# A change to a kernel

A Trainium2 kernel in raw Bass. Each change is traced through the code before it is run; then its result is given, and at the end why.

## The inputs

From the reference program:

~~~python
D_MODEL = 1024
BATCH = 1
SEQ = 256
DEPTH = 1
DEC_BATCH = 1
DEC_SEQ = 1024
PAST_LEN = 128
N_ATTN_HEADS = 8
N_KV_HEADS = 2
ATTN_HEAD_DIM = 64
WINDOW = 128
ATTN_BLOCK = 128
ROPE_THETA = 10000.0
N_GLA_HEADS = 4
GLA_KEY_DIM = 64
GLA_VALUE_DIM = 128
GLA_GATE_RANK = 16
GLA_GATE_NORMALIZER = 16.0
GLA_CHUNK = 64
D_FF = 2816
EPS = 1e-6
ATTN_Q = N_ATTN_HEADS * ATTN_HEAD_DIM
ATTN_KV = N_KV_HEADS * ATTN_HEAD_DIM
GLA_QK = N_GLA_HEADS * GLA_KEY_DIM
GLA_V = N_GLA_HEADS * GLA_VALUE_DIM
MIX_WIDTH = ATTN_Q + GLA_V
IN_SPLIT_OFFSETS = [ATTN_Q, ATTN_Q + ATTN_KV, ATTN_Q + 2 * ATTN_KV, ATTN_Q + 2 * ATTN_KV + GLA_QK, ATTN_Q + 2 * ATTN_KV + 2 * GLA_QK, ATTN_Q + 2 * ATTN_KV + 2 * GLA_QK + GLA_V, ATTN_Q + 2 * ATTN_KV + 2 * GLA_QK + 2 * GLA_V, ATTN_Q + 2 * ATTN_KV + 2 * GLA_QK + 2 * GLA_V + GLA_GATE_RANK]
IN_PROJ_WIDTH = ATTN_Q + 2 * ATTN_KV + 2 * GLA_QK + 2 * GLA_V + 2 * GLA_GATE_RANK
kernel_name = 'hymba_swa_gla_macaron_encoder'
def setup_inputs(seed: int = 0) -> dict:
    key = jax.random.key(seed)
    ks = jax.random.split(key, 24)
    f32 = jnp.float32
    def w(k, shape, fan_in):
        return jax.random.normal(k, shape, f32) * (fan_in ** -0.5)
    def gain(k, shape):
        return 1.0 + 0.01 * jax.random.normal(k, shape, f32)
    return {
        'x_prompt': jax.random.normal(ks[0], (BATCH, SEQ, D_MODEL), f32),
        'x_sample': jax.random.normal(ks[1], (DEC_BATCH, DEC_SEQ, D_MODEL), f32),
        'norm_ffn1': gain(ks[2], (DEPTH, D_MODEL)),
        'w_ffn1_gate': w(ks[3], (DEPTH, D_MODEL, D_FF), D_MODEL),
        'w_ffn1_up': w(ks[4], (DEPTH, D_MODEL, D_FF), D_MODEL),
        'w_ffn1_down': w(ks[5], (DEPTH, D_FF, D_MODEL), D_FF),
        'norm_mix': gain(ks[6], (DEPTH, D_MODEL)),
        'w_in': w(ks[7], (DEPTH, D_MODEL, IN_PROJ_WIDTH), D_MODEL),
        'attn_sink': 0.5 * jax.random.normal(ks[8], (DEPTH, N_ATTN_HEADS), f32),
        'w_gla_decay_fwd': w(ks[9], (DEPTH, GLA_GATE_RANK, GLA_QK), GLA_GATE_RANK),
        'b_gla_decay_fwd': 0.1 * jax.random.normal(ks[10], (DEPTH, GLA_QK), f32),
        'w_gla_decay_bwd': w(ks[11], (DEPTH, GLA_GATE_RANK, GLA_QK), GLA_GATE_RANK),
        'b_gla_decay_bwd': 0.1 * jax.random.normal(ks[12], (DEPTH, GLA_QK), f32),
        'gla_out_norm': gain(ks[13], (DEPTH, GLA_VALUE_DIM)),
        'w_out': w(ks[14], (DEPTH, MIX_WIDTH, D_MODEL), MIX_WIDTH),
        'norm_ffn2': gain(ks[15], (DEPTH, D_MODEL)),
        'w_ffn2_gate': w(ks[16], (DEPTH, D_MODEL, D_FF), D_MODEL),
        'w_ffn2_up': w(ks[17], (DEPTH, D_MODEL, D_FF), D_MODEL),
        'w_ffn2_down': w(ks[18], (DEPTH, D_FF, D_MODEL), D_FF),
        'norm_final': gain(ks[19], (D_MODEL,)),
    }
def setup_inputs(seed=0):
    import zlib
    import numpy as np
    out = dict(_drawn_inputs(seed))
    spreads = {}
    factors = {'norm_ffn1': 8.0,
     'norm_mix': 6.739,
     'attn_sink': 8.0,
     'b_gla_decay_fwd': 4.622,
     'b_gla_decay_bwd': 4.784,
     'gla_out_norm': 8.0,
     'norm_ffn2': 8.0,
     'norm_final': 5.676}
    for name, (base, spread) in spreads.items():
        noise = np.random.default_rng([zlib.crc32(name.encode()), seed]).standard_normal(out[name].shape)
        drawn = base * np.exp(spread * noise) if base else spread * noise
        out[name] = __import__('jax').numpy.asarray(drawn.astype(out[name].dtype))
    for name, factor in factors.items():
        out[name] = (out[name] * factor).astype(out[name].dtype)
    return out
~~~

## The kernel

This version passes the check below. Parts that the changes do not touch are left out, as marked.

~~~python
from contextlib import ExitStack
import concourse.bass as bass
import numpy as np
from concourse import mybir
F32 = mybir.dt.float32
F32R = mybir.dt.float32r
BF16 = mybir.dt.bfloat16
ALU = mybir.AluOpType
ACT = mybir.ActivationFunctionType
AX = mybir.AxisListType
P = 128
D_MODEL = 1024
KT = D_MODEL // P
SEQS = (256, 1024)
TOK = sum(SEQS)
TT = TOK // P
D_FF = 2816
GROUPS = D_FF // (2 * P)
CHUNKS = ((0, 512), (512, 512), (1024, 256))
NCH = len(CHUNKS)
NORM_COLS = 256
NORM_STEPS = TOK // NORM_COLS
EPS = 1e-6
HEADS, KV, HD = 8, 2, 64
HPG = HEADS // KV
GLA_HEADS, DK, DV, RANK = 4, 64, 128, 16
GATE_NORM = 16.0
C = 64
# ... lines 29 to 38 left out
RAW, SPLIT = 3, 3
U_IN = 6 * GROUPS
U_TAIL = U_IN + IN_TILES
U_OUT = U_TAIL + 1
U_FFN2 = U_OUT + KT
U_END = U_FFN2 + 6 * GROUPS
NEG = -1e30
def build(nc, x_prompt, x_sample, norm_ffn1, w_ffn1_gate, w_ffn1_up, w_ffn1_down, norm_mix, w_in, attn_sink,
# ... lines 47 to 50 left out
    with ctx:
        def sb(name, shape, dt=F32, scope=ctx):
            return scope.enter_context(nc.sbuf_tensor(name, shape, dt))
        def sem(name):
            return ctx.enter_context(nc.semaphore(name))
        xT = sb("xT", [P, KT, TOK])
        w_raw = [sb(f"w_raw{s}", [P, KT, P]) for s in range(RAW)]
        w_hi = [sb(f"w_hi{s}", [P, KT, P], F32R) for s in range(SPLIT)]
        w_lo = [sb(f"w_lo{s}", [P, KT, P], F32R) for s in range(SPLIT)]
        ident = sb("ident", [P, P])
        ident_bf = sb("ident_bf", [P, P], BF16)
        ones = sb("ones", [P, P])
        gains = sb("gains", [P, 4, KT])
        gla_gain = sb("gla_gain", [P, 1])
        decay_bias = sb("decay_bias", [P, GLA_HEADS])
        sinks = sb("sinks", [P, HEADS])
        neg_sinks = sb("neg_sinks", [P, HEADS])
# ... lines 68 to 87 stand in the diff
            gvT = [sb(f"gvT{j}", [P, TOK], scope=s) for j in range(2)]
            w_dec = [sb(f"w_dec{j}", [2 * RANK, P], scope=s) for j in range(2)]
            gla_z = sb("gla_z", [P, TOK], scope=s)
            gla_t = sb("gla_t", [P, TOK], scope=s)
            gla_b = sb("gla_b", [P, TOK], scope=s)
# ... lines 93 to 104 left out
        with ExitStack() as s:
# ... lines 106 to 118 left out
            with ExitStack() as r:
                vT = sb("vT", [P, TOK], scope=r)
                k_sw = sb("k_sw", [HD, KV, TOK], scope=r)
                window_f = sb("window_f", [P, TT, 2, P], scope=r)
# ... lines 123 to 140 stand in the diff
        IN_USED, IN_FREE = 2 * NCH, NCH
        in_stored = [sem(f"in_stored{j}") for j in range(3)]
        o_hi, o_lo, out_done, out_added = (sem(n) for n in ("o_hi", "o_lo", "out_done", "out_added"))
        G = named("gla", "ld_once zeroed gate z abs exp ln log scan eb enb qe edge diff es ks ke vT vN kT kN scores "
                         "masked_f masked_b masked u state o o_kept")
        g_ld = [sem(f"gla_ld{j}") for j in range(2)]
        gn = named("gla_norm", "ld silu square sum mean sqrt rstd scaled gated")
        T = named("attn", "ld pads cosd sind keys vT vN window qcos qsin qrot s max negm dsink p es den rden turned "
# ... lines 149 to 163 stand in the diff
            s = 0 if n < SEQ_CHUNKS[0] else 1
            return seq_slot[s] + 1 + n - seq_chunk0[s]
        u_col = (lambda n: (2 + n % 2) * 512 + n // 2 * P, lambda n: (4 + 2 * (n % 2)) * 512 + n // 2 * P)
# ... lines 167 to 177 stand in the diff
                sp.dma_start(gla_gain[:, :], gla_out_norm.rearrange("a p -> p a")).then_inc(ld_const, 16)
                for half, b in enumerate((b_gla_decay_fwd, b_gla_decay_bwd)):
                    sp.dma_start(decay_bias[half * DK:(half + 1) * DK, :],
                                 b[0].rearrange("(h d) -> d h", d=DK)).then_inc(ld_const, 16)
            sp.dma_start(sinks[:, :], attn_sink[0:1, :].to_broadcast([P, HEADS])).then_inc(ld_const, 16)
            def load_unit(unit, slot, src, cols=P):
                sp.wait_ge(w_lo_ready, unit + 1)
                sp.dma_start(w_raw[slot][:, :, 0:cols], src).then_inc(w_loaded[slot], 16)
            def ffn_units(base, wg, wu, wd, i):
                for j, src in enumerate((col_unit(wg, i * 2 * P), col_unit(wu, i * 2 * P),
                                         col_unit(wg, i * 2 * P + P), col_unit(wu, i * 2 * P + P),
                                         row_unit(wd, i * 2 * P), row_unit(wd, i * 2 * P + P))):
# ... lines 190 to 198 stand in the diff
            with sp.Fori(1, GROUPS) as i:
                ffn_units(0, w_ffn1_gate, w_ffn1_up, w_ffn1_down, i)
            with sp.Fori(0, IN_TILES // 3) as i:
# ... lines 202 to 208 left out
            sp.wait_ge(in_done, IN_USED + NCH * (IN_TILES + 1))
# ... lines 210 to 213 left out
            def gla_loads(h, p):
                for half in range(2):
                    rows = slice(half * DK, (half + 1) * DK)
# ... lines 217 to 241 left out
            def q_loads(b, p):
                cols = bass.ds(b * P, P)
                sp.dma_start(q_in[p][:, :, :], aq[:, :, cols]).then_inc(t_ld[p], 16)
                for to, of in halves:
                    sp.dma_start(q_sw[p][to, :, :], aq[of, :, cols]).then_inc(t_ld[p], 16)
# ... lines 247 to 252 left out
            for u in range(U_OUT + RAW, U_FFN2):
                load_unit(u, u % RAW, col_unit(w_out, (u - U_OUT) * P))
# ... lines 255 to 266 stand in the diff
            def split_lo(unit, slot):
                pool.wait_ge(w_hi_ready, unit + 1)
                nc.gpsimd.tensor_tensor(w_lo[slot][:, :, :], w_raw[slot][:, :, :], w_hi[slot][:, :, :].bitcast(F32),
                                        ALU.subtract).then_inc(w_lo_ready, 1)
            early = U_OUT + RAW
# ... lines 272 to 277 left out
            with pool.Fori(0, TT // 2) as i:
                for p in range(2):
                    b = 2 * i + p
                    cols = bass.ds(b * P, P)
# ... lines 282 to 285 left out
                    nc.gpsimd.tensor_tensor(q_sw[p][:, :, :], q_sw[p][:, :, :],
                                            sin[:, cols].unsqueeze(1).to_broadcast([HD, HEADS, P]),
                                            ALU.mult).then_inc(T["qsin"], 1)
# ... lines 289 to 291 left out
                    nc.gpsimd.tensor_tensor(q_rot[p][:, :, :], q_in[p][:, :, :], q_sw[p][:, :, :],
                                            ALU.add).then_inc(T["qrot"], 1)
            rest = U_END - early
            with pool.Fori(0, rest // 3) as i:
                for j in range(3):
                    split_lo(early + 3 * i + j, (early + j) % 3)
            for u in range(early + rest // 3 * 3, U_END):
# ... lines 299 to 335 stand in the diff
                    nc.scalar.activation(w_hi[j % SPLIT][:, :, :], w_raw[j % RAW][:, :, :],
                                         ACT.Copy).then_inc(w_hi_ready, 1)
                act.wait_ge(A["dn_done"], DN_USED + 24 * i)
                split(1)
                split(2)
                for s in range(6):
                    t, (c0, n) = s // NCH, CHUNKS[s % NCH]
# ... lines 343 to 371 stand in the diff
                nc.scalar.activation(w_hi[(j + 1) % SPLIT][:, :, :], w_raw[(j + 1) % RAW][:, :, :],
                                     ACT.Copy).then_inc(w_hi_ready, 1)
                act.wait_ge(in_moved, IN_FREE + NCH * v + NCH)
                rows = 2 * RANK if tail else P
                act.dma_start(proj[bass.ds(v * P, rows), :], stage[j][0:rows, :]).then_inc(in_stored[j], 16)
# ... lines 377 to 380 left out
            act.wait_ge(in_done, IN_USED + NCH * IN_TILES)
# ... lines 382 to 435 left out
            def attend(u, i, r, first, drain):
# ... lines 437 to 449 left out
                if not (first and r < 4):
                    act.wait_ge(T["oT"], u - 3)
                    cols = bass.ds((2 * i + (r - 4) // 4) * P, P)
                    nc.scalar.copy(o_raw[:, (r - 4) % 4, cols], ps[:, 7, 0:P]).then_inc(T["o_kept"], 1)
# ... lines 454 to 458 left out
            for r in range(4):
                attend(TT // 2 * 8 + r, TT // 2, r, False, True)
            act.wait_ge(T["o_kept"], OT_FREE + HPG * TT)
            act.wait_ge(T["s"], S_FREE + HPG * TT)
# ... lines 463 to 548 stand in the diff
            in_unit(IN_TILES // 3, 0, IN_TILES, 2 * RANK)
            for p in range(2):
                v.memset(w_dec[p][:, :], 0.0).then_inc(G["zeroed"], 1)
            for s, n in enumerate(SEQ_CHUNKS):
# ... lines 553 to 636 left out
            def attend(u, r, first, drain):
# ... lines 638 to 661 left out
                if not (first and r < 1) and not (drain and r >= 1):
# ... lines 663 to 666 left out
                    v.reciprocal(new[:, RDEN, :], new[:, RDEN, :]).then_inc(T["rden"], 1)
# ... lines 668 to 673 left out
            for r in range(4):
                attend(TT // 2 * 8 + r, r, False, True)
            for c, (c0, n) in enumerate(CHUNKS):
                for k in range(KT):
# ... lines 678 to 708 stand in the diff
                mm(out, hi, rhs_lo, start=False, stop=False)
                return mm(out, lo, rhs_hi, start=False, stop=last)
            def project(bank, c, wslot, width=P):
                c0, n = CHUNKS[c]
                for k in range(KT):
# ... lines 714 to 785 stand in the diff
            in_unit(0, IN_TILES, 2 * RANK)
            pe.wait_ge(G["ld_once"], 48)
            pe.wait_ge(in_moved, IN_FREE + NCH * (IN_TILES + 1))
            for h in range(GLA_HEADS):
# ... lines 790 to 793 left out
                for c, (c0, n) in enumerate(CHUNKS):
                    mm(ps[:, c, 0:n], w_dec[p][:, :], rT[:, c0:c0 + n], start=True, stop=True).then_inc(G["gate"], 1)
                for c, (c0, n) in enumerate(CHUNKS):
                    for t in range(c0 // P, (c0 + n) // P):
                        last = nc.tensor.transpose(ps[:, 4 + c, t * P - c0:(t + 1) * P - c0],
# ... lines 799 to 803 left out
                for c, (c0, n) in enumerate(CHUNKS):
                    for t in range(c0 // P, (c0 + n) // P):
                        last = nc.tensor.transpose(ps[:, 4 + c, t * P - c0:(t + 1) * P - c0],
# ... lines 807 to 809 left out
                for c, (c0, n) in enumerate(CHUNKS):
                    if c:
                        pe.wait_ge(G["masked_b"], NCH * h + c)
                    for t in range(c0 // P, (c0 + n) // P):
                        for d in range(2):
                            rows = slice(d * DK, (d + 1) * DK)
                            last = mm(ps[:, d, t * P - c0:(t + 1) * P - c0], gla_z[rows, t * P:(t + 1) * P],
# ... lines 817 to 857 left out
            def attend(u, i, r, first, drain):
# ... lines 859 to 870 left out
                if not (first and r < 3) and not (drain and r >= 3):
# ... lines 872 to 876 left out
                    for e in range(2):
                        for j in range(3):
                            last = mm(ps[:, 6, e * HD:(e + 1) * HD], probsT[:, e, j, :],
# ... lines 880 to 882 left out
                if not (first and r < 2) and not (drain and r >= 2):
# ... lines 884 to 886 left out
                    for e in range(2):
                        for j in range(3):
                            last = nc.tensor.transpose(ps[:, 4 + e, j * P:(j + 1) * P],
# ... lines 890 to 900 left out
            for r in range(4):
                attend(TT // 2 * 8 + r, TT // 2, r, False, True)
            def out_unit(n, slot):
                pe.wait_ge(w_lo_ready, LO + U_OUT + n + 1)
                for c in range(NCH):
# ... lines 906 to 919 stand in the diff
    pos = np.concatenate([np.arange(s, dtype=np.float32) for s in SEQS])
    ang = inv_freq[:, None] * pos[None, :]
# ... lines 922 to 925 left out
    first = [0, SEQS[0] // P]
    last = [SEQS[0] // P - 1, TT - 1]
# ... lines 928 to 956 left out
~~~

## The check

Each version is built for the chip and then run in the instruction-level simulator with its race detector on. The run must end, and the outputs must be finite and agree with the reference within bounds. A version can fail by a data race, a semaphore race, a deadlock, NaN or inf, wrong values, a read of memory that it has not written, or a refusal by the build. The simulator fills memory that was never written with NaN and refuses most reads of bytes that still belong to an earlier tile. The race detector takes semaphore waits and drains, with what follows from them, as order. Queue order serves between TensorE's matmuls and transposes, except in the row-tile case below; on another engine it does not order a compute instruction's write after an earlier compute instruction's read, whatever the distance. It also counts as data races, when nothing orders them, two engines on one PSUM bank and 32-partition quadrant, reads included; two matmuls from different row tiles of one tiling mode into one bank and quadrant; and two Pool instructions in which different Q7 cores both read or both write the same 16 partitions, the cores being counted from each operand's start partition. A wait on an engine's compute instruction covers its earlier compute instructions. Most reads of SBUF or PSUM bytes last written under another tensor's name are refused, padding included.

## Change 1, to the kernel above

~~~diff
--- before.py
+++ after.py
@@ -68,20 +68,21 @@
         with ExitStack() as s:
             hid_hi = sb("hid_hi", [P, 2, TOK], F32R, s)
             hid_lo = sb("hid_lo", [P, 2, TOK], F32R, s)
-            silu = [sb(f"silu{j}", [P, 512], scope=s) for j in range(2)]
-            prod = [sb(f"prod{j}", [P, 512], scope=s) for j in range(2)]
-            square = [sb(f"square{j}", [P, NORM_COLS], scope=s) for j in range(2)]
-            rstd = sb("rstd", [P, NORM_COLS], scope=s)
-            normed = sb("normed", [P, KT, NORM_COLS], scope=s)
+            scaled_g, scaled_u, silu, prod = ([sb(f"{n}{j}", [P, 512], scope=s) for j in range(2)]
+                                              for n in ("scaled_g", "scaled_u", "silu", "prod"))
         with ExitStack() as s:
             stage = [sb(f"stage{j}", [P, TOK], scope=s) for j in range(3)]
         with ExitStack() as s:
-            x_in = [sb(f"x_in{j}", [P, D_MODEL], scope=s) for j in range(2)]
+            x_in = [sb(f"x_in{j}", [P, D_MODEL], scope=s) for j in range(4)]
+        with ExitStack() as s:
             y_out = [sb(f"y_out{j}", [P, D_MODEL], scope=s) for j in range(2)]
+            normed = [sb(f"normed{j}", [P, KT, P], scope=s) for j in range(2)]
         o_raw = sb("o_raw", [P, KT, TOK])
         with ExitStack() as s:
             h_hi = sb("h_hi", [P, KT, TOK], F32R, s)
             h_lo = sb("h_lo", [P, KT, TOK], F32R, s)
+            rstd = sb("rstd", [P, TOK], scope=s)
+            square = [sb(f"square{j}", [P, CHUNKS[j][1]], scope=s) for j in range(NCH)]
         with ExitStack() as s:
             gq = [sb(f"gq{j}", [P, TOK], scope=s) for j in range(2)]
             gk = [sb(f"gk{j}", [P, TOK], scope=s) for j in range(2)]
@@ -123,18 +124,19 @@
         MX, NEGM, DSINK, SUM, ESINK, RDEN = range(6)
         ps = ctx.enter_context(nc.psum_tensor("ps", [P, 8, 512], F32))
         GU, DN = 0, 4
+        SUMS = (2, 3, 2)
         psf = ps[:, :, :].rearrange("p b n -> p (b n)")
         ld_const, const_bf, const_ones, const_neg = (sem(n) for n in ("ld_const", "const_bf", "const_ones", "const_neg"))
         w_loaded = [sem(f"w_loaded{s}") for s in range(RAW)]
         w_hi_ready, w_lo_ready = sem("w_hi_ready"), sem("w_lo_ready")
         LO = RAW
-        x_loaded = [sem(f"x_loaded{j}") for j in range(2)]
+        x_loaded = [sem(f"x_loaded{j}") for j in range(4)]
         x_turned, x_kept_act, x_kept_dve = sem("x_turned"), sem("x_kept_act"), sem("x_kept_dve")
         def named(prefix, names):
             return {k: sem(f"{prefix}_{k}") for k in names.split()}
-        norm_names = "square sum mean sqrt rstd scaled hi lo"
+        norm_names = "square sum mean sqrt rstd hi lo"
         N1, NM, N2, NF = (named(n, norm_names) for n in ("norm_ffn1", "norm_mix", "norm_ffn2", "norm_final"))
-        ffn_names = "gate_used gu_done silu prod hid_hi hid_lo dn_done dn_added"
+        ffn_names = "gate_used gu_done gate_rs up_rs silu prod hid_hi hid_lo dn_done dn_added"
         A1, A2 = named("ffn1", ffn_names), named("ffn2", ffn_names)
         GU_FREE, DN_USED, DN_FREE = 2, 1, 4
         in_done, in_moved = sem("in_done"), sem("in_moved")
@@ -149,15 +151,13 @@
                           "pT_act pT_dve pv o_nat oT o_kept")
         S_FREE, P_FREE, PT_FREE, ON_FREE, OT_FREE = 8, 4, 1, 2, 1
         t_ld = [sem(f"attn_ld{j}") for j in range(2)]
-        y_turned, y_kept_act, y_kept_dve = sem("y_turned"), sem("y_kept_act"), sem("y_kept_dve")
+        y_scaled, y_turned, y_kept = sem("y_scaled"), sem("y_turned"), sem("y_kept")
         y_stored = [sem(f"y_stored{j}") for j in range(2)]
         N_CONST_LD = 9
         def col_unit(w, col, cols=P):
             return w[0].rearrange("(k p) n -> p k n", p=P)[:, :, bass.ds(col, cols)]
         def row_unit(w, row):
             return w[0][bass.ds(row, P), :].rearrange("p (k n) -> p k n", k=KT)
-        def chunk_of(step):
-            return [-(-(c0 + n) // NORM_COLS) * KT for c0, n in CHUNKS][step]
         seq_slot = (0, SEQ_CHUNKS[0] + 2)
         seq_chunk0 = (0, SEQ_CHUNKS[0])
         def state_slot(n):
@@ -167,11 +167,12 @@
         block = ctx.enter_context(nc.Block())
         @block.sync
         def _(sp):
-            for j in range(2):
-                sp.sem_inc(y_stored[j], 16)
             sp.dma_start(ident[:, :], c_ident).then_inc(ld_const, 16)
-            for t in range(2):
-                sp.dma_start(x_in[t][:, :], x_prompt[0][t * P:(t + 1) * P, :]).then_inc(x_loaded[t], 16)
+            def x_load(t):
+                src = x_prompt[0][t * P:(t + 1) * P, :] if t < 2 else x_sample[0][(t - 2) * P:(t - 1) * P, :]
+                sp.dma_start(x_in[t % 4][:, :], src).then_inc(x_loaded[t % 4], 16)
+            for t in range(4):
+                x_load(t)
             with nc.allow_non_contiguous_dma(reason="small parameter columns"):
                 for n, g in enumerate((norm_ffn1[0], norm_mix[0], norm_ffn2[0], norm_final)):
                     sp.dma_start(gains[:, n, :], g.rearrange("(k p) -> p k", p=P)).then_inc(ld_const, 16)
@@ -190,9 +191,9 @@
                     load_unit(base + j + 6 * i, j % RAW, src)
             for j, w in enumerate((w_ffn1_gate, w_ffn1_up)):
                 load_unit(j, j, col_unit(w, 0))
-            for t in range(2, TT):
-                sp.wait_ge(x_turned, 2 * (t - 1))
-                sp.dma_start(x_in[t % 2][:, :], x_sample[0][(t - 2) * P:(t - 1) * P, :]).then_inc(x_loaded[t % 2], 16)
+            for t in range(4, TT):
+                sp.wait_ge(x_turned, 2 * (t - 3))
+                x_load(t)
             for j, src in enumerate((col_unit(w_ffn1_gate, P), col_unit(w_ffn1_up, P),
                                      row_unit(w_ffn1_down, 0), row_unit(w_ffn1_down, P)), 2):
                 load_unit(j, j % RAW, src)
@@ -255,12 +256,11 @@
             with sp.Fori(0, GROUPS) as i:
                 ffn_units(U_FFN2, w_ffn2_gate, w_ffn2_up, w_ffn2_down, i)
             for t in range(TT):
-                sp.wait_ge(y_kept_act, 2 + t + 1)
-                sp.wait_ge(y_kept_dve, 2 + t + 1)
+                sp.wait_ge(y_kept, 2 * t + 2)
                 dst = y_prompt[0][t * P:(t + 1) * P, :] if t < 2 else y_sample[0][(t - 2) * P:(t - 1) * P, :]
                 sp.dma_start(dst, y_out[t % 2][:, :]).then_inc(y_stored[t % 2], 16)
             for j in range(2):
-                sp.wait_ge(y_stored[j], 16 + 16 * (TT // 2))
+                sp.wait_ge(y_stored[j], 16 * (TT // 2))
         @block.gpsimd
         def _(pool):
             pool.sem_inc(w_lo_ready, LO)
@@ -299,37 +299,44 @@
                 split_lo(u, u % 3)
         @block.scalar
         def _(act):
-            act.sem_inc(x_kept_act, 2)
             for j in range(3):
                 act.sem_inc(in_stored[j], 16)
             act.sem_inc(T["p"], P_FREE)
             act.sem_inc(T["pT_act"], PT_FREE)
             act.sem_inc(T["o_kept"], OT_FREE)
-            act.sem_inc(y_kept_act, 2)
             def split_hi(unit, slot):
                 uses = 16 * (unit // RAW + 1) if isinstance(unit, int) else unit
                 act.wait_ge(w_loaded[slot], uses)
                 nc.scalar.activation(w_hi[slot][:, :, :], w_raw[slot][:, :, :], ACT.Copy).then_inc(w_hi_ready, 1)
             def loads_of(base, per, i, j):
                 return 16 * (base // RAW + j // RAW + 1) + 16 * (per // RAW) * i
-            def norm(N, x_ready, final=False):
-                x_ready()
-                with act.Fori(0, NORM_STEPS) as q:
-                    cols = bass.ds(q * NORM_COLS, NORM_COLS)
+            def gained_hi(N, gain, c, k):
+                c0, n = CHUNKS[c]
+                nc.scalar.activation(h_hi[:, k, c0:c0 + n], xT[:, k, c0:c0 + n], ACT.Copy,
+                                     scale=gains[:, gain, k:k + 1]).then_inc(N["hi"], 1)
+            def squares(N, c, k, idx, ring):
+                c0, n = CHUNKS[c]
+                if idx >= ring:
+                    act.wait_ge(N["sum"], idx - ring + 1)
+                nc.scalar.activation(square[idx % ring][:, 0:n], xT[:, k, c0:c0 + n], ACT.Square
+                                     ).then_inc(N["square"], 1)
+            def roots(N):
+                for c, (c0, n) in enumerate(CHUNKS):
+                    act.wait_ge(N["mean"], c + 1)
+                    nc.scalar.activation(rstd[:, c0:c0 + n], rstd[:, c0:c0 + n], ACT.Sqrt).then_inc(N["sqrt"], 1)
+            def ffn_end(A, N, gain, final=False):
+                done = DN_FREE + 24 * (GROUPS - 1)
+                for c in range(NCH):
                     for k in range(KT):
-                        act.wait_ge(N["sum"], KT * q + k + 1)
-                        nc.scalar.activation(square[k % 2][:, :], xT[:, k, cols], ACT.Square).then_inc(N["square"], 1)
-                    act.wait_ge(N["mean"], 2 + q + 1)
-                    nc.scalar.activation(rstd[:, :], rstd[:, :], ACT.Sqrt).then_inc(N["sqrt"], 1)
-                    if final:
-                        for e in range(2):
-                            act.wait_ge(y_turned, 4 + 4 * q + 2 * e + 1)
-                            act.wait_ge(y_stored[e], 16 + 16 * q)
-                            nc.scalar.copy(y_out[e][:, 0:512], ps[:, 2 + 2 * e, :]).then_inc(y_kept_act, 1)
-                    else:
+                        act.wait_ge(A["dn_added"], done + KT * c + k + 1)
+                        if not final:
+                            gained_hi(N, gain, c, k)
+                    if c:
                         for k in range(KT):
-                            act.wait_ge(N["scaled"], KT * q + k + 1)
-                            nc.scalar.activation(h_hi[:, k, cols], normed[:, k, :], ACT.Copy).then_inc(N["hi"], 1)
+                            squares(N, c - 1, k, KT * (c - 1) + k, 2)
+                for k in range(KT):
+                    squares(N, NCH - 1, k, KT * (NCH - 1) + k, 2)
+                roots(N)
             def ffn_body(A, base, i, last=False):
                 def split(j):
                     act.wait_ge(w_loaded[j % RAW], loads_of(base, 6, i, j))
@@ -343,29 +350,37 @@
                     if s % NCH == 2:
                         act.wait_ge(A["gate_used"], 2 * i + t + 1)
                         split(3 + 2 * t)
-                    act.wait_ge(A["gu_done"], 6 * i + s + 1)
-                    nc.scalar.activation(silu[s % 2][:, 0:n], ps[:, GU + 2 * (s % 2), 0:n],
-                                         ACT.Silu).then_inc(A["silu"], 1)
-                    act.wait_ge(A["prod"], GU_FREE + 6 * i + s + 1)
+                    act.wait_ge(A["gate_rs"], 6 * i + s + 1)
+                    nc.scalar.activation(silu[s % 2][:, 0:n], scaled_g[s % 2][:, 0:n], ACT.Silu).then_inc(A["silu"], 1)
+                    act.wait_ge(A["prod"], 6 * i + s + 1)
                     nc.scalar.activation(hid_hi[:, t, c0:c0 + n], prod[s % 2][:, 0:n],
                                          ACT.Copy).then_inc(A["hid_hi"], 1)
                     if s % NCH == 2 and not (last and t == 1):
+                        act.wait_ge(A["gu_done"], 6 * i + s + 1)
                         split(4 + 2 * t)
-            with act.Fori(0, TT // 2) as i:
-                for p in range(2):
-                    act.wait_ge(x_turned, 4 * i + 2 * p + 1)
-                    nc.scalar.copy(xT[:, 0:4, bass.ds(2 * P * i + P * p, P)],
-                                   ps[:, 2 * p, :].rearrange("p (k n) -> p k n", k=4)).then_inc(x_kept_act, 1)
-            act.wait_ge(w_loaded[0], 16)
-            nc.scalar.activation(w_hi[0][:, :, :], w_raw[0][:, :, :], ACT.Copy).then_inc(w_hi_ready, 1)
-            def x_in_ready():
-                act.wait_ge(x_kept_act, 2 + TT)
-                act.wait_ge(x_kept_dve, 2 + TT)
-                act.wait_ge(ld_const, 16 * N_CONST_LD)
-            norm(N1, x_in_ready)
+            for c, (c0, n) in enumerate(CHUNKS):
+                for t in range(c0 // P, (c0 + n) // P):
+                    act.wait_ge(x_turned, 2 * t + 1)
+                    nc.scalar.copy(xT[:, 0:4, t * P:(t + 1) * P],
+                                   ps[:, 4 + 2 * (t % 2), :].rearrange("p (k n) -> p k n", k=4)).then_inc(x_kept_act, 1)
+                act.wait_ge(x_kept_act, (c0 + n) // P)
+                act.wait_ge(x_kept_dve, (c0 + n) // P)
+                if c == 0:
+                    act.wait_ge(ld_const, 16 * N_CONST_LD)
+                for k in range(KT):
+                    gained_hi(N1, 0, c, k)
+                if c == 0:
+                    act.wait_ge(w_loaded[0], 16)
+                    nc.scalar.activation(w_hi[0][:, :, :], w_raw[0][:, :, :], ACT.Copy).then_inc(w_hi_ready, 1)
+                else:
+                    for k in range(KT):
+                        squares(N1, c - 1, k, KT * (c - 1) + k, 2)
+            for k in range(KT):
+                squares(N1, NCH - 1, k, KT * (NCH - 1) + k, 2)
+            roots(N1)
             with act.Fori(0, GROUPS) as i:
                 ffn_body(A1, 0, i)
-            norm(NM, lambda: act.wait_ge(A1["dn_added"], DN_FREE + 24 * GROUPS))
+            ffn_end(A1, NM, 1)
             def in_unit(i, j, v, tail=False):
                 act.wait_ge(in_done, IN_USED + NCH * v - NCH)
                 act.wait_ge(w_loaded[(j + 1) % RAW], loads_of(U_IN, 3, i, j + 1))
@@ -463,86 +478,118 @@
             for c, (c0, n) in enumerate(CHUNKS):
                 for k in range(KT):
                     nc.scalar.activation(h_hi[:, k, c0:c0 + n], o_raw[:, k, c0:c0 + n], ACT.Copy).then_inc(o_hi, 1)
-            for n in range(KT - 2):
-                act.wait_ge(out_done, NCH * (n + 1))
-                split_hi(U_OUT + RAW + n, (U_OUT + RAW + n) % SPLIT)
-            norm(N2, lambda: act.wait_ge(out_added, IN_FREE + NCH * KT))
+            for n in range(KT):
+                if n < KT - 2:
+                    act.wait_ge(out_done, NCH * (n + 1))
+                    split_hi(U_OUT + RAW + n, (U_OUT + RAW + n) % SPLIT)
+                for c in range(NCH):
+                    act.wait_ge(out_added, IN_FREE + NCH * n + c + 1)
+                    if n == KT - 1:
+                        act.wait_ge(out_done, NCH * n + c + 1)
+                        for k in range(KT):
+                            gained_hi(N2, 2, c, k)
+                    squares(N2, c, n, NCH * n + c, 3)
+            roots(N2)
             with act.Fori(0, GROUPS - 1) as i:
                 ffn_body(A2, U_FFN2, i)
             ffn_body(A2, U_FFN2, GROUPS - 1, last=True)
-            norm(NF, lambda: act.wait_ge(A2["dn_added"], DN_FREE + 24 * GROUPS), final=True)
+            ffn_end(A2, NF, 3, final=True)
+            for t in range(TT):
+                for half in range(2):
+                    act.wait_ge(y_turned, 2 * t + half + 1)
+                    if t >= 2 and half == 0:
+                        act.wait_ge(y_stored[t % 2], 16 * (t // 2))
+                    nc.scalar.copy(y_out[t % 2][:, half * 512:(half + 1) * 512],
+                                   ps[:, 4 + 2 * (t % 2) + half, :]).then_inc(y_kept, 1)
         @block.vector
         def _(dve):
             v = nc.vector
-            dve.sem_inc(x_kept_dve, 2)
-            for N in (N1, NM, N2, NF):
-                dve.sem_inc(N["mean"], 2)
             for A in (A1, A2):
-                dve.sem_inc(A["prod"], GU_FREE)
+                dve.sem_inc(A["up_rs"], GU_FREE)
                 dve.sem_inc(A["dn_added"], DN_FREE)
             dve.sem_inc(in_moved, IN_FREE)
             dve.sem_inc(out_added, IN_FREE)
             dve.sem_inc(T["pT_dve"], PT_FREE)
             dve.sem_inc(T["o_nat"], ON_FREE)
-            dve.sem_inc(y_kept_dve, 2)
             v.memset(ones[:, :], 1.0).then_inc(const_ones, 1)
             dve.wait_ge(ld_const, 16 * N_CONST_LD)
             v.tensor_copy(ident_bf[:, :], ident[:, :]).then_inc(const_bf, 1)
             v.tensor_scalar(neg_sinks[:, :], sinks[:, :], -1.0, None, ALU.mult).then_inc(const_neg, 1)
-            with dve.Fori(0, TT // 2) as i:
-                for p in range(2):
-                    dve.wait_ge(x_turned, 4 * i + 2 * p + 2)
-                    v.tensor_copy(xT[:, 4:8, bass.ds(2 * P * i + P * p, P)],
-                                  ps[:, 2 * p + 1, :].rearrange("p (k n) -> p k n", k=4)).then_inc(x_kept_dve, 1)
-            def norm(N, gain, final=False):
-                with dve.Fori(0, NORM_STEPS) as q:
-                    cols = bass.ds(q * NORM_COLS, NORM_COLS)
-                    dve.wait_ge(N["sum"], 2 + KT * q + KT)
-                    v.tensor_scalar(rstd[:, :], ps[:, 6 + 0, 0:NORM_COLS], 1.0 / D_MODEL, EPS,
-                                    ALU.mult, ALU.add).then_inc(N["mean"], 1)
-                    dve.wait_ge(N["sqrt"], q + 1)
-                    v.reciprocal(rstd[:, :], rstd[:, :]).then_inc(N["rstd"], 1)
-                    dve.wait_ge(N["rstd"], q + 1)
-                    if final:
-                        dve.wait_ge(y_turned, 4 * q + 4)
+            def gained_lo(N, gain, c, k, idx):
+                c0, n = CHUNKS[c]
+                dve.wait_ge(N["hi"], idx + 1)
+                v.scalar_tensor_tensor(out=h_lo[:, k, c0:c0 + n], in0=xT[:, k, c0:c0 + n], scalar=gains[:, gain, k:k + 1],
+                                       in1=h_hi[:, k, c0:c0 + n].bitcast(F32), op0=ALU.mult, op1=ALU.subtract
+                                       ).then_inc(N["lo"], 1)
+            def mean(N, c, bank):
+                c0, n = CHUNKS[c]
+                dve.wait_ge(N["sum"], KT * (c + 1) if N is not N2 else KT * NCH)
+                v.tensor_scalar(rstd[:, c0:c0 + n], ps[:, bank, 0:n], 1.0 / D_MODEL, EPS, ALU.mult, ALU.add
+                                ).then_inc(N["mean"], 1)
+            def invert(N, c):
+                c0, n = CHUNKS[c]
+                dve.wait_ge(N["sqrt"], c + 1)
+                v.reciprocal(rstd[:, c0:c0 + n], rstd[:, c0:c0 + n]).then_inc(N["rstd"], 1)
+            for c, (c0, n) in enumerate(CHUNKS):
+                for t in range(c0 // P, (c0 + n) // P):
+                    dve.wait_ge(x_turned, 2 * t + 2)
+                    v.tensor_copy(xT[:, 4:8, t * P:(t + 1) * P],
+                                  ps[:, 5 + 2 * (t % 2), :].rearrange("p (k n) -> p k n", k=4)).then_inc(x_kept_dve, 1)
+                for k in range(KT):
+                    gained_lo(N1, 0, c, k, KT * c + k)
+                if c:
+                    mean(N1, c - 1, SUMS[c - 1])
+            mean(N1, NCH - 1, SUMS[NCH - 1])
+            for c in range(NCH):
+                invert(N1, c)
+            def ffn_body(A, N, i, last=None):
+                for s in range(6):
+                    t, c = s // NCH, s % NCH
+                    c0, n = CHUNKS[c]
+                    b = s % 2
+                    r = rstd[:, c0:c0 + n]
+                    if t == 0:
+                        dve.wait_ge(N["rstd"], c + 1)
+                    dve.wait_ge(A["gu_done"], 6 * i + s + 1)
+                    v.tensor_tensor(scaled_g[b][:, 0:n], r, ps[:, GU + 2 * b, 0:n], ALU.mult).then_inc(A["gate_rs"], 1)
+                    v.tensor_tensor(scaled_u[b][:, 0:n], r, ps[:, GU + 2 * b + 1, 0:n], ALU.mult
+                                    ).then_inc(A["up_rs"], 1)
+                    dve.wait_ge(A["silu"], 6 * i + s + 1)
+                    dve.wait_ge(A["up_rs"], GU_FREE + 6 * i + s + 1)
+                    v.tensor_tensor(prod[b][:, 0:n], silu[b][:, 0:n], scaled_u[b][:, 0:n], ALU.mult
+                                    ).then_inc(A["prod"], 1)
+                    dve.wait_ge(A["hid_hi"], 6 * i + s + 1)
+                    v.tensor_tensor(hid_lo[:, t, c0:c0 + n], prod[b][:, 0:n], hid_hi[:, t, c0:c0 + n].bitcast(F32),
+                                    ALU.subtract).then_inc(A["hid_lo"], 1)
+                for c, (c0, n) in enumerate(CHUNKS):
                     for k in range(KT):
-                        v.scalar_tensor_tensor(out=normed[:, k, :], in0=xT[:, k, cols], scalar=gains[:, gain, k:k + 1],
-                                               in1=rstd[:, :], op0=ALU.mult, op1=ALU.mult).then_inc(N["scaled"], 1)
-                    if final:
-                        for e in range(2):
-                            dve.wait_ge(y_turned, 4 + 4 * q + 2 * e + 2)
-                            dve.wait_ge(y_stored[e], 16 + 16 * q)
-                            v.tensor_copy(y_out[e][:, 512:1024], ps[:, 3 + 2 * e, :]).then_inc(y_kept_dve, 1)
-                    else:
-                        for k in range(KT):
-                            dve.wait_ge(N["hi"], KT * q + k + 1)
-                            v.tensor_tensor(h_lo[:, k, cols], normed[:, k, :], h_hi[:, k, cols].bitcast(F32),
-                                            ALU.subtract).then_inc(N["lo"], 1)
-            def ffn(A):
-                with dve.Fori(0, GROUPS) as i:
-                    for s in range(6):
-                        t, (c0, n) = s // NCH, CHUNKS[s % NCH]
-                        dve.wait_ge(A["silu"], 6 * i + s + 1)
-                        v.tensor_tensor(prod[s % 2][:, 0:n], silu[s % 2][:, 0:n], ps[:, GU + 2 * (s % 2) + 1, 0:n],
-                                        ALU.mult).then_inc(A["prod"], 1)
-                        dve.wait_ge(A["hid_hi"], 6 * i + s + 1)
-                        v.tensor_tensor(hid_lo[:, t, c0:c0 + n], prod[s % 2][:, 0:n],
-                                        hid_hi[:, t, c0:c0 + n].bitcast(F32), ALU.subtract).then_inc(A["hid_lo"], 1)
-                    for c, (c0, n) in enumerate(CHUNKS):
-                        for k in range(KT):
-                            m = KT * c + k
-                            dve.wait_ge(A["dn_done"], DN_USED + 24 * i + m + 1)
-                            v.scalar_tensor_tensor(out=xT[:, k, c0:c0 + n], in0=ps[:, DN + m % 4, 0:n], scalar=0.5,
-                                                   in1=xT[:, k, c0:c0 + n], op0=ALU.mult,
-                                                   op1=ALU.add).then_inc(A["dn_added"], 1)
-            norm(N1, 0)
-            ffn(A1)
-            norm(NM, 1)
+                        m = KT * c + k
+                        dve.wait_ge(A["dn_done"], DN_USED + 24 * i + m + 1)
+                        v.scalar_tensor_tensor(out=xT[:, k, c0:c0 + n], in0=ps[:, DN + m % 4, 0:n], scalar=0.5,
+                                               in1=xT[:, k, c0:c0 + n], op0=ALU.mult,
+                                               op1=ALU.add).then_inc(A["dn_added"], 1)
+                    if last:
+                        last(c)
+            def ffn(A, N, last):
+                with dve.Fori(0, GROUPS - 1) as i:
+                    ffn_body(A, N, i)
+                ffn_body(A, N, GROUPS - 1, last)
+            def to_mix(c):
+                for k in range(KT):
+                    gained_lo(NM, 1, c, k, KT * c + k)
+                if c:
+                    mean(NM, c - 1, SUMS[c - 1])
+            ffn(A1, N1, to_mix)
+            mean(NM, NCH - 1, SUMS[NCH - 1])
+            for c in range(NCH):
+                invert(NM, c)
             def in_unit(i, j, vv, rows=P):
                 dve.wait_ge(in_stored[j], 16 + 16 * i)
                 for c, (c0, n) in enumerate(CHUNKS):
                     dve.wait_ge(in_done, IN_USED + NCH * vv + c + 1)
-                    v.tensor_copy(stage[j][0:rows, c0:c0 + n], ps[0:rows, c, 0:n]).then_inc(in_moved, 1)
+                    dve.wait_ge(NM["rstd"], c + 1)
+                    v.tensor_tensor(stage[j][0:rows, c0:c0 + n], rstd[0:rows, c0:c0 + n], ps[0:rows, 4 + c, 0:n],
+                                    ALU.mult).then_inc(in_moved, 1)
             with dve.Fori(0, IN_TILES // 3) as i:
                 for j in range(3):
                     in_unit(i, j, 3 * i + j)
@@ -678,31 +725,40 @@
                     dve.wait_ge(o_hi, KT * c + k + 1)
                     v.tensor_tensor(h_lo[:, k, c0:c0 + n], o_raw[:, k, c0:c0 + n], h_hi[:, k, c0:c0 + n].bitcast(F32),
                                     ALU.subtract).then_inc(o_lo, 1)
-            def out_unit(n, i):
-                row = n if isinstance(n, int) else bass.ds(n, 1)
+            def out_unit(n, first=False):
                 for c, (c0, w) in enumerate(CHUNKS):
                     dve.wait_ge(out_done, NCH * n + c + 1)
-                    x = xT[:, row, c0:c0 + w]
-                    y = ps[:, c, 0:w] if isinstance(n, int) else ps[:, c:c + 1, 0:w]
-                    v.tensor_tensor(x, y, x, ALU.add).then_inc(out_added, 1)
-            with dve.Fori(0, KT // 3) as i:
-                for j in range(3):
-                    out_unit(3 * i + j, i)
-            for n in range(KT // 3 * 3, KT):
-                out_unit(n, None)
-            norm(N2, 2)
-            ffn(A2)
-            norm(NF, 3, final=True)
+                    v.tensor_tensor(xT[:, n, c0:c0 + w], ps[:, c, 0:w], xT[:, n, c0:c0 + w], ALU.add
+                                    ).then_inc(out_added, 1)
+            for n in range(KT):
+                out_unit(n)
+            for c in range(NCH):
+                for k in range(KT):
+                    gained_lo(N2, 2, c, k, KT * c + k)
+            for c in range(NCH):
+                mean(N2, c, 4 + c)
+            for c in range(NCH):
+                invert(N2, c)
+            ffn(A2, N2, lambda c: mean(NF, c - 1, SUMS[c - 1]) if c else None)
+            mean(NF, NCH - 1, SUMS[NCH - 1])
+            for c, (c0, n) in enumerate(CHUNKS):
+                invert(NF, c)
+                dve.wait_ge(NF["rstd"], c + 1)
+                for t in range(c0 // P, (c0 + n) // P):
+                    cols = slice(t * P, (t + 1) * P)
+                    if t >= 2:
+                        dve.wait_ge(y_turned, 2 * t - 2)
+                    for k in range(KT):
+                        v.scalar_tensor_tensor(out=normed[t % 2][:, k, :], in0=xT[:, k, cols],
+                                               scalar=gains[:, 3, k:k + 1], in1=rstd[:, cols],
+                                               op0=ALU.mult, op1=ALU.mult).then_inc(y_scaled, 1)
         @block.tensor
         def _(pe):
             mm = nc.tensor.matmul
-            for N in (N1, NM, N2, NF):
-                pe.sem_inc(N["sum"], 2)
             for A in (A1, A2):
                 pe.sem_inc(A["dn_done"], DN_USED)
             pe.sem_inc(in_done, IN_USED)
             pe.sem_inc(T["s"], S_FREE)
-            pe.sem_inc(y_turned, 4)
             def mm3(out, wslot, wk, rhs_hi, rhs_lo, first, last, width=P):
                 hi, lo = w_hi[wslot][:, wk, 0:width], w_lo[wslot][:, wk, 0:width]
                 mm(out, hi, rhs_hi, start=first, stop=False)
@@ -714,72 +770,74 @@
                     last = mm3(ps[0:width, bank, 0:n], wslot, k, h_hi[:, k, c0:c0 + n], h_lo[:, k, c0:c0 + n],
                                k == 0, k == KT - 1, width)
                 return last
-            def norm(N, final=False):
-                pe.wait_ge(const_ones, 1)
-                with pe.Fori(0, NORM_STEPS) as q:
-                    pe.wait_ge(N["mean"], 2 + q)
+            def sums(N, c, bank):
+                if c == 2:
+                    pe.wait_ge(N["mean"], 1)
+                for k in range(KT):
+                    pe.wait_ge(N["square"], KT * c + k + 1)
+                    mm(ps[:, bank, 0:CHUNKS[c][1]], ones[:, :], square[(KT * c + k) % 2][:, 0:CHUNKS[c][1]],
+                       start=(k == 0), stop=(k == KT - 1)).then_inc(N["sum"], 1)
+            def h_ready(N, c):
+                pe.wait_ge(N["lo"], KT * (c + 1))
+            def ffn_body(A, N, base, i, last=None):
+                for s in range(6):
+                    t, c = s // NCH, s % NCH
+                    g_slot, u_slot = 2 * t % SPLIT, (2 * t + 1) % SPLIT
+                    if t == 0:
+                        h_ready(N, c)
+                    if s == 1:
+                        pe.wait_ge(N["mean"], NCH)
+                    if c == 0:
+                        pe.wait_ge(w_lo_ready, LO + base + 6 * i + 2 * t + 1)
+                    pe.wait_ge(A["up_rs"], 6 * i + s + 1)
+                    done = project(GU + 2 * (s % 2), c, g_slot)
+                    if c == NCH - 1:
+                        done.then_inc(A["gate_used"], 1)
+                    if c == 0:
+                        pe.wait_ge(w_lo_ready, LO + base + 6 * i + 2 * t + 2)
+                    project(GU + 2 * (s % 2) + 1, c, u_slot).then_inc(A["gu_done"], 1)
+                pe.wait_ge(w_lo_ready, LO + base + 6 * i + 6)
+                for c, (c0, n) in enumerate(CHUNKS):
+                    pe.wait_ge(A["hid_lo"], 6 * i + NCH + c + 1)
                     for k in range(KT):
-                        pe.wait_ge(N["square"], KT * q + k + 1)
-                        mm(ps[:, 6, 0:NORM_COLS], ones[:, :], square[k % 2][:, :], start=(k == 0),
-                           stop=(k == KT - 1)).then_inc(N["sum"], 1)
-                    if final:
-                        pe.wait_ge(N["scaled"], KT * q + KT)
-                        for e in range(2):
-                            pe.wait_ge(y_kept_act, 2 * q + e + 1)
-                            pe.wait_ge(y_kept_dve, 2 * q + e + 1)
-                            for half in range(2):
-                                for kk in range(4):
-                                    last = nc.tensor.transpose(ps[:, 2 + 2 * e + half, kk * P:(kk + 1) * P],
-                                                               normed[:, 4 * half + kk, e * P:(e + 1) * P], ident[:, :])
-                                last.then_inc(y_turned, 1)
-            def h_ready(N, c):
-                pe.wait_ge(N["lo"], KT * -(-(CHUNKS[c][0] + CHUNKS[c][1]) // NORM_COLS))
-            def ffn(A, N, base):
-                with pe.Fori(0, GROUPS) as i:
-                    for s in range(6):
-                        t, c = s // NCH, s % NCH
-                        g_slot, u_slot = 2 * t % SPLIT, (2 * t + 1) % SPLIT
-                        if t == 0:
-                            h_ready(N, c)
-                        if c == 0:
-                            pe.wait_ge(w_lo_ready, LO + base + 6 * i + 2 * t + 1)
-                        pe.wait_ge(A["prod"], 6 * i + s + 1)
-                        last = project(GU + 2 * (s % 2), c, g_slot)
-                        if c == NCH - 1:
-                            last.then_inc(A["gate_used"], 1)
-                        if c == 0:
-                            pe.wait_ge(w_lo_ready, LO + base + 6 * i + 2 * t + 2)
-                        project(GU + 2 * (s % 2) + 1, c, u_slot).then_inc(A["gu_done"], 1)
-                    pe.wait_ge(w_lo_ready, LO + base + 6 * i + 6)
-                    for c, (c0, n) in enumerate(CHUNKS):
-                        pe.wait_ge(A["hid_lo"], 6 * i + NCH + c + 1)
-                        for k in range(KT):
-                            m = KT * c + k
-                            pe.wait_ge(A["dn_added"], 24 * i + m + 1)
-                            for t in range(2):
-                                last = mm3(ps[:, DN + m % 4, 0:n], (4 + t) % SPLIT, k, hid_hi[:, t, c0:c0 + n],
-                                           hid_lo[:, t, c0:c0 + n], t == 0, t == 1)
-                            last.then_inc(A["dn_done"], 1)
+                        m = KT * c + k
+                        pe.wait_ge(A["dn_added"], 24 * i + m + 1)
+                        for t in range(2):
+                            done = mm3(ps[:, DN + m % 4, 0:n], (4 + t) % SPLIT, k, hid_hi[:, t, c0:c0 + n],
+                                       hid_lo[:, t, c0:c0 + n], t == 0, t == 1)
+                        done.then_inc(A["dn_done"], 1)
+                    if last and c:
+                        sums(last, c - 1, SUMS[c - 1])
+                if last:
+                    sums(last, NCH - 1, SUMS[NCH - 1])
+            def ffn(A, N, base, after):
+                with pe.Fori(0, GROUPS - 1) as i:
+                    ffn_body(A, N, base, i)
+                ffn_body(A, N, base, GROUPS - 1, after)
             pe.wait_ge(ld_const, 16 * N_CONST_LD)
-            with pe.Fori(0, TT // 2) as i:
-                for p in range(2):
-                    pe.wait_ge(x_loaded[p], 16 * i + 16)
-                    pe.wait_ge(x_kept_act, 2 * i + p + 1)
-                    pe.wait_ge(x_kept_dve, 2 * i + p + 1)
+            pe.wait_ge(const_ones, 1)
+            for c, (c0, n) in enumerate(CHUNKS):
+                for t in range(c0 // P, (c0 + n) // P):
+                    pe.wait_ge(x_loaded[t % 4], 16 * (t // 4 + 1))
+                    if t >= 2:
+                        pe.wait_ge(x_kept_act, t - 1)
+                        pe.wait_ge(x_kept_dve, t - 1)
                     for half in range(2):
                         for k in range(4):
-                            last = nc.tensor.transpose(ps[:, 2 * p + half, k * P:(k + 1) * P],
-                                                       x_in[p][:, (4 * half + k) * P:(4 * half + k + 1) * P], ident[:, :])
+                            last = nc.tensor.transpose(ps[:, 4 + 2 * (t % 2) + half, k * P:(k + 1) * P],
+                                                       x_in[t % 4][:, (4 * half + k) * P:(4 * half + k + 1) * P],
+                                                       ident[:, :])
                         last.then_inc(x_turned, 1)
-            norm(N1)
-            ffn(A1, N1, 0)
-            norm(NM)
+                if c:
+                    sums(N1, c - 1, SUMS[c - 1])
+            sums(N1, NCH - 1, SUMS[NCH - 1])
+            ffn(A1, N1, 0, NM)
             def in_unit(j, vv, width=P):
                 pe.wait_ge(w_lo_ready, LO + U_IN + vv + 1)
                 for c in range(NCH):
                     h_ready(NM, c)
                     pe.wait_ge(in_moved, NCH * vv + c + 1)
-                    project(c, c, j, width).then_inc(in_done, 1)
+                    project(4 + c, c, j, width).then_inc(in_done, 1)
             with pe.Fori(0, IN_TILES // 3) as i:
                 for j in range(3):
                     in_unit(j, 3 * i + j)
@@ -906,14 +964,26 @@
                     pe.wait_ge(o_lo, KT * (c + 1))
                     pe.wait_ge(out_added, NCH * n + c + 1)
                     project(c, c, slot).then_inc(out_done, 1)
-            with pe.Fori(0, KT // 3) as i:
-                for j in range(3):
-                    out_unit(3 * i + j, (U_OUT + j) % SPLIT)
-            for n in range(KT // 3 * 3, KT):
+            def tile_sums(k):
+                for c, (_, n) in enumerate(CHUNKS):
+                    pe.wait_ge(N2["square"], NCH * k + c + 1)
+                    mm(ps[:, 4 + c, 0:n], ones[:, :], square[c][:, 0:n], start=(k == 0), stop=(k == KT - 1)
+                       ).then_inc(N2["sum"], 1)
+            for n in range(KT):
                 out_unit(n, (U_OUT + n) % SPLIT)
-            norm(N2)
-            ffn(A2, N2, U_FFN2)
-            norm(NF, final=True)
+                if n:
+                    tile_sums(n - 1)
+            tile_sums(KT - 1)
+            ffn(A2, N2, U_FFN2, NF)
+            for t in range(TT):
+                pe.wait_ge(y_scaled, KT * (t + 1))
+                if t >= 2:
+                    pe.wait_ge(y_kept, 2 * t - 2)
+                for half in range(2):
+                    for k in range(4):
+                        last = nc.tensor.transpose(ps[:, 4 + 2 * (t % 2) + half, k * P:(k + 1) * P],
+                                                   normed[t % 2][:, 4 * half + k, :], ident[:, :])
+                    last.then_inc(y_turned, 1)
 def shape_constants():
     half = HD // 2
     inv_freq = np.float32(10000.0) ** (-np.arange(half, dtype=np.float32) / np.float32(half))
~~~

### Trace

1. The hunks, in order.
- Buffers: `scaled_g`/`scaled_u` are added. `x_in` grows to 4. `normed` joins `y_out`. `rstd` becomes [P,1280] and, with three `square` tiles, sits behind `h_lo`.
- Semaphores: `SUMS=(2,3,2)`; `gate_rs`, `up_rs`, `y_scaled` and `y_kept` are added, `scaled` is dropped.
- SP: four x loads in flight, new y waits.
- ACT: gained x is split into `h_hi`; squares, roots and FFN waits are reworked; the y copies are ACT's alone.
- DVE: the root is applied after the projections, with peeled last FFN trips.
- PE: sums move to banks 2/3 or 4..6, x transposes to banks 4..7, in-projection to 4..6, and `tile_sums` is added.

2. Space. `xT` 40960 plus nine weight tiles 36864 is 77824. The small tensors add 512+256+512+128+4+16+32+32 = 1492, giving 79316, or about 79.4 kB padded. `o_raw` adds 40960. The h scope is 81920 + 5120 + 2048 + 2048 + 1024 = 92160. The sum is about 212.5 kB against about 208 KiB (the Trainium skill's SBUF page). It fits narrowly. The scopes ahead of `o_raw` need at most 20480+16384 = 36864, below `o_raw`'s extent.

3. Input. Slot t%4 is reloaded at t=4 after `x_turned`>=2 and at t=9 after 12, which is tile 5 turned. PE waits `x_loaded` 16*(t//4+1): 16 at t=3, 48 at t=8. Banks 4/5 at t=2 need both kept counts >=1; banks 6/7 at t=9 need >=8. Does `gained_hi` read DVE's half of `xT` early? ACT waits both counts at 4, 8 and 10. DVE reads `h_hi` only after N1 `hi`.

4. N1 sums. Chunk 0 goes to bank 2, chunk 1 to bank 3, and chunk 2 to bank 2 again after `mean`>=1. ACT squares chunk c-1 after turning chunk c; `idx>=2` waits `sum` idx-1, so the ring of two is safe. DVE takes mean 0 after `gained_lo` of chunk 1, and PE issues sums 0 before chunk 2's transposes. Each item in these queues depends on earlier work only, so there is no cycle. Widths match: the third chunk uses 256 columns, which fits either 512-wide `square` slot.

5. FFN body. `up_rs` starts at 2. PE at s=0 of trip 0 waits 1, at s=2 waits 3 (s=0 read), and at trip 5 s=0 waits 31 (29 reads, trip 4's s=4). At s=1 PE waits `mean`>=3 before banks 2/3. Is `scaled_g[b]` overwritten while ACT reads it? DVE passed `silu` s-1 before step s, so silu s-2 is done. `scaled_u[b]` is covered by `hid_hi`, `silu[b]` by ACT's unpadded `prod` wait. `prod[b]` is a DVE write after DVE's own read in `hid_lo` s-2. The intervening wait on `up_rs` of step s is on a later DVE instruction, hence covers that read. DVE operands: one PSUM input each, which is legal.

6. Weight splits. `split(4)` fills slot 1 after `gu_done` s=2; `split(6)` fills slot 0 after s=5; `split(3)` and `split(5)` follow `gate_used`. The last reader is complete each time. `last=True` skips only unit 6 of the final trip.

7. Last FFN trip, i=10. Can sums 0 overwrite bank 2 while DVE reads s=5? Before it PE waits `dn_added` up to 240+16, that is 252 real adds, all issued after DVE's s=5 reads, so it is ordered. ACT waits 4+240+8c+k+1 before reading `xT`. That implies the gate/up projections finished, so `h_hi` may be overwritten. DVE's `mean(NM,0)` overwrites `rstd` chunk 0 after its own reads, which the `up_rs` wait at s=5 covers. Order: PE down 0, down 1, sums 0, down 2, sums 1, sums 2; ACT squares 0 after adds 1; DVE adds 2 after mean 0. No cycle.

8. In-projection. Banks 4..6 were last read by down adds. PE's sums 2 needed squares that ACT issued after `dn_added` reached 4+264, so these reads are done. `in_moved` then guards each bank. The tail uses 32 partitions in both operands. Scaling after projection equals normalizing before it, since `rstd` is per token; gain stays per input row.

9. Aliasing of `rstd` after the mixer input. `rstd` occupies h-scope bytes 81920..87039, reused by GLA tensors. DVE is now the last reader, after `in_done`. PE's gate matmuls wait full `in_moved`, so work behind them is ordered. Does a DVE memset following the tail, in the left-out body of `for s, n in enumerate(SEQ_CHUNKS)`, fall there? Queue order would not cover it. Its address and waits are not printed; `w_dec` itself is at 30720..31743. The loads that follow line 209 may have further waits, also not printed. This stays open.

10. Output projection. PE runs `out_unit(n)` then `tile_sums(n-1)`. ACT's square at 3n+c waits `sum` 3n+c-2: for n=1, c=0 that is 1, from `tile_sums(0)`, which needs only out_unit(1) before it. Unit n=3's weights come from ACT's n=0 and n=7's from n=4, so no cycle. At n=7 ACT waits `out_done` 21+c+1 before overwriting `h_hi`. Square writes wait `out_added`, behind the attention readers. Splits end with n=5, which is U_FFN2.

11. FFN2 start. Banks 0/1 wait N2 `lo`>=8, which DVE issues after its last output add. Banks 4..6 hold sums until `mean`=3, waited at s=1, before any down product.

12. Output. `normed` overlies `hid_hi`/`hid_lo`; DVE reaches it only after PE's final sums, issued after every down matmul. At t=2 DVE waits `y_turned` 2, PE waits `y_kept` 2, ACT waits `y_stored[0]` 16. At t=9 they wait 16, 16 and 64. SP waits 20, then 80 per slot. `y_out` is written in full, both halves.

13. Removed preincrements (`prod`, `mean`, `sum`, `x_kept`, `y_turned`, `y_stored`) match waits rewritten without their offsets. `dn_added`, `dn_done`, `in_moved` and `out_added` keep theirs. The semaphore total grows by two.

14. Weighing: no printed line fails. The riskiest new access is sums into bank 2 beside the FFN reads, closed by `pe.wait_ge(A["dn_added"], 24 * i + m + 1)`. The remaining doubts are the unseen GLA memsets over `rstd` and the narrow space margin. The forecast is a pass.

Verdict before the run: it passes the check (chance of passing: 75 in 100).

### Result

The version passed the check.

## Why change 1 passed

A near version failed with a data race:

~~~text
RaceCondition: Single-core race (core 0)
WRITE(h_hi) without proper synchronization with prior op READ(h_hi) which is PE instruction #7397, but this WRITE is only synchronized with PE instructions through #7394.
Prior Instruction I-6327 :  PE Matmult out=[dt.float32@ps_set:[[4096, 128], [1, 512]]] in=[dt.float32r@h_hi_set:[[10240, 128], [1, 512]], dt.float32r@w_lo2_set:[[1024, 128], [1, 128]]] start_tensor_calc=False stop_tensor_calc=False tile_size=(128, 128) tile_position=(0, 0) 
[cut]
~~~

From that version to this one:

~~~diff
--- before.py
+++ after.py
@@ -485,5 +485,8 @@
                 for c in range(NCH):
                     act.wait_ge(out_added, IN_FREE + NCH * n + c + 1)
-                    gained_hi(N2, 2, c, n)
+                    if n == KT - 1:
+                        act.wait_ge(out_done, NCH * n + c + 1)
+                        for k in range(KT):
+                            gained_hi(N2, 2, c, k)
                     squares(N2, c, n, NCH * n + c, 3)
             roots(N2)
@@ -728,11 +731,9 @@
                     v.tensor_tensor(xT[:, n, c0:c0 + w], ps[:, c, 0:w], xT[:, n, c0:c0 + w], ALU.add
                                     ).then_inc(out_added, 1)
-                if n:
-                    for c in range(NCH):
-                        gained_lo(N2, 2, c, n - 1, NCH * (n - 1) + c)
             for n in range(KT):
                 out_unit(n)
             for c in range(NCH):
-                gained_lo(N2, 2, c, KT - 1, NCH * (KT - 1) + c)
+                for k in range(KT):
+                    gained_lo(N2, 2, c, k, KT * c + k)
             for c in range(NCH):
                 mean(N2, c, 4 + c)
@@ -778,5 +779,5 @@
                        start=(k == 0), stop=(k == KT - 1)).then_inc(N["sum"], 1)
             def h_ready(N, c):
-                pe.wait_ge(N["lo"], KT * (c + 1) if N is not N2 else KT * NCH)
+                pe.wait_ge(N["lo"], KT * (c + 1))
             def ffn_body(A, N, base, i, last=None):
                 for s in range(6):
~~~

The easiest place to break is the reuse of `h_hi` at the output projection. For every n, `project(c, c, slot)` reads all eight k rows of `h_hi` in chunk c, so no row is free until the last unit, n = 7, has read that chunk.

`if n == KT - 1:` delays `gained_hi` until then. The wait on `out_done` for `NCH * n + c + 1` (22, 23, 24) puts each chunk's writes after its last read. The preceding `out_added` wait already implies this, because DVE adds only after the same `out_done`. The condition on n is therefore what matters.

The near version wrote row n at every n. At n = 0, ACT had waited for `out_done` 3 through the split, so it was ordered only with unit 0. The message fits: PE is covered through #7394, and #7397 is the third matmul later. That is likely unit 1's first `mm(out, lo, rhs_hi)`, reading `h_hi` with `w_lo2`. The write is likely chunk 0, row 0, which later units still needed.

`h_lo` is safe because all `gained_lo` calls follow DVE's last `out_unit`. Both are now chunk-major, matching `h_ready`'s `KT * (c + 1)`.

The deciding rule, from the check's text and the message, is that a write needs a semaphore order after another engine's earlier read.

The trace in hindsight. The forecast was right. Step 10 decided it: "At n=7 ACT waits `out_done` 21+c+1 before overwriting `h_hi`". It gave this central reuse one sentence, and step 14 ranked another access as riskiest.

Step 7 is false in "252 real adds, all issued after DVE's s=5 reads". Trips 0 to 9 supply 240 of them; only the last 12 belong to trip 10 and follow its s=5 reads. Reaching 252 still orders the bank, so the conclusion stands.

Step 9 left the GLA writes over `rstd` open because their lines are left out. The pass settles that for the simulator, and it settles the space doubt of step 2 for the build. A chip run: not run.

To carry over. When an operand buffer is refilled inside a loop over output tiles, check whether every later output tile still reads all its rows. Where every later output tile does read them, a wait for the current tile's result frees the buffer only at the last tile.
